# A change to a kernel

A Trainium2 kernel in Tile. Each change is traced through the code before it is run; then its result is given, and at the end why.

## The inputs

From the reference program:

~~~python
D_MODEL = 2048
BATCH = 1
SEQ = 256
DEPTH = 2
CHUNK = 64
Q_BLOCK = 128
HEAD_DIM = 128
EPS = 1e-6
A_HEADS = 6
A_DIM = A_HEADS * HEAD_DIM
B_HEADS = 6
B_Q_LORA = 512
B_KV_LORA = 256
B_NOPE = 128
B_ROPE = 64
B_V = 128
B_DIM = B_HEADS * B_V
ROPE_THETA = 10000.0
C_HEADS = 4
C_QK = 64
C_V = 2 * C_QK
C_DIM = C_HEADS * C_V
REL_BUCKETS = 32
REL_MAX_DIST = 128
D_MIX = A_DIM + B_DIM + C_DIM
IN_SIZES = (A_DIM, A_DIM, A_DIM, A_HEADS, A_DIM,
            B_Q_LORA, B_KV_LORA, B_ROPE, B_DIM,
            2 * C_HEADS * C_QK, 2 * C_HEADS * C_QK, C_DIM, C_DIM)
IN_OFFSETS = tuple(int(v) for v in np.cumsum(IN_SIZES)[:-1])
N_IN = int(sum(IN_SIZES))
kernel_name = "hybrid_fox_mla_diff_stream_encoder"
_drawn_inputs = setup_inputs
def setup_inputs(seed: int = 0) -> dict:
    key = jax.random.key(seed)
    ks = jax.random.split(key, 20)
    nrm = lambda k, shape, s: jax.random.normal(k, shape, jnp.float32) * s
    return {
        "x": nrm(ks[0], (BATCH, SEQ, D_MODEL), 1.0),
        "norm_g": 1.0 + nrm(ks[1], (DEPTH, D_MODEL), 0.02),
        "w_in": nrm(ks[2], (DEPTH, D_MODEL, N_IN), D_MODEL ** -0.5),
        "b_forget": jax.random.uniform(ks[3], (DEPTH, A_HEADS), jnp.float32, 1.0, 4.0),
        "mla_q_norm_g": 1.0 + nrm(ks[4], (DEPTH, B_Q_LORA), 0.02),
        "w_uq": nrm(ks[5], (DEPTH, B_Q_LORA, B_HEADS * (B_NOPE + B_ROPE)), B_Q_LORA ** -0.5),
        "mla_kv_norm_g": 1.0 + nrm(ks[6], (DEPTH, B_KV_LORA), 0.02),
        "w_ukv": nrm(ks[7], (DEPTH, B_KV_LORA, B_HEADS * (B_NOPE + B_V)), B_KV_LORA ** -0.5),
        "lambda_q1": nrm(ks[8], (DEPTH, C_QK), 0.1),
        "lambda_k1": nrm(ks[9], (DEPTH, C_QK), 0.1),
        "lambda_q2": nrm(ks[10], (DEPTH, C_QK), 0.1),
        "lambda_k2": nrm(ks[11], (DEPTH, C_QK), 0.1),
        "diff_subln_g": 1.0 + nrm(ks[12], (DEPTH, C_V), 0.02),
        "rel_bias": nrm(ks[13], (REL_BUCKETS, C_HEADS), 0.5),
        "w_out": nrm(ks[14], (DEPTH, D_MIX, D_MODEL), D_MIX ** -0.5),
        "final_norm_g": 1.0 + nrm(ks[15], (D_MODEL,), 0.02),
    }
def setup_inputs(seed=0):
    import zlib
    import numpy as np
    out = dict(_drawn_inputs(seed))
    spreads = {}
    factors = {'norm_g': 3.759,
     'mla_q_norm_g': 8.0,
     'mla_kv_norm_g': 8.0,
     'lambda_q1': 5.182,
     'lambda_k1': 2.682,
     'lambda_q2': 3.393,
     'lambda_k2': 4.754,
     'diff_subln_g': 8.0,
     'final_norm_g': 2.745}
    for name, (base, spread) in spreads.items():
        noise = np.random.default_rng([zlib.crc32(name.encode()), seed]).standard_normal(out[name].shape)
        drawn = base * np.exp(spread * noise) if base else spread * noise
        out[name] = __import__('jax').numpy.asarray(drawn.astype(out[name].dtype))
    for name, factor in factors.items():
        out[name] = (out[name] * factor).astype(out[name].dtype)
    return out
~~~

## The kernel

This version passes the check below.

~~~python
import math
from contextlib import ExitStack
import numpy as np
import concourse.bass as bass
import concourse.tile as tile
from concourse import mybir
from concourse._compat import with_exitstack
F32 = mybir.dt.float32
F32R = mybir.dt.float32r
I32 = mybir.dt.int32
AF = mybir.ActivationFunctionType
ALU = mybir.AluOpType
P = 128
D = 2048
S = 256
L = 2
KC = D // P
EPS = 1e-6
NA, NB, NC = 6, 6, 4
QL, KVL, ROPE = 512, 256, 64
SCALE_A = 1.0 / math.sqrt(128)
SCALE_B = 1.0 / math.sqrt(192)
SCALE_C = 1.0 / math.sqrt(64)
BIG = 1.0e30
FLT_BIG = 3.0e38
LAM_INIT = [0.8 - 0.6 * math.exp(-0.3 * l) for l in range(L)]
OFF = {}
_o = 0
for _n, _s in (("aq", 768), ("ak", 768), ("av", 768), ("af", 6), ("ag", 768), ("cq", QL), ("ckv", KVL),
               ("kr", ROPE), ("bg", 768), ("dq", 512), ("dk", 512), ("dv", 512), ("dg", 512)):
    OFF[_n] = _o
    _o += _s
NAT = {"n0": 384 + 6 + ROPE, "n1": 384, "n2": 512}
def layer_slots():
    t = ["n0"]
    t += [f"cq{i}" for i in range(4)] + [f"ckv{i}" for i in range(2)]
    for h in range(3):
        t += [f"aq{h}", f"ak{h}", f"ag{h}"]
    t += ["n1"]
    for h in range(3, 6):
        t += [f"aq{h}", f"ak{h}"] + ([f"ag{h}"] if h < 5 else ["n2", "ag5", "uqr"])
    for h in range(4):
        t += [f"dq{h}", f"dk{h}"] + ([f"dg{h}"] if h < 1 else [])
    for h in range(6):
        t += [f"uqk{h}"] + ([f"uv{h}"] if h % 2 == 0 else []) + [f"bg{h}"]
    t += ["dg1", "dg2", "dg3"]
    t += [f"wo{i}" for i in range(KC)]
    return t
def parts_of(name):
    if name in NAT:
        return [2 * NAT[name]] * 8
    if name == "uqr":
        return [2 * 384] * 2
    if name.startswith("uqk"):
        return [768]
    if name.startswith("uv"):
        return [512]
    return [1024] * 2
SLOTS = [(l, n) for l in range(L) for n in layer_slots()]
PARTS = []
_off = 0
for _l, _n in SLOTS:
    for _w in parts_of(_n):
        PARTS.append((_off, _w))
        _off += P * _w
WTOT = _off
MAXW = max(w for _, w in PARTS)
MIXED = [("a", h) for h in range(6)] + [("d", 0)] + [("b", h) for h in range(4)] + [
    ("d", 1), ("d", 2), ("b", 4), ("b", 5), ("d", 3)]
BLK = ((0, slice(0, 128)), (1, slice(128, 384)))
G0, GF, GQ, GKV, GS, NCOL = 0, 32, 48, 56, 60, 62
CMA, CMB, CID, CTR, CCO, CSI, NCST = 0, 128, 384, 512, 768, 896, 1024
@with_exitstack
def trunk(ctx: ExitStack, tc: tile.TileContext, xT, ws, cols, rows, relw, csts, oneh, out):
    nc = tc.nc
    PSUM = bass.MemoryType.PSUM
    const = ctx.enter_context(tc.tile_pool(name="const", bufs=1))
    wp = ctx.enter_context(tc.tile_pool(name="wp", bufs=1))
    ap_ = ctx.enter_context(tc.tile_pool(name="act", bufs=1))
    tp = ctx.enter_context(tc.tile_pool(name="tmp", bufs=2))
    dr = ctx.enter_context(tc.tile_pool(name="dr", bufs=1, space=bass.MemoryType.DRAM))
    pj = ctx.enter_context(tc.tile_pool(name="pj", bufs=3, space=PSUM))
    pss = ctx.enter_context(tc.tile_pool(name="pss", bufs=2, space=PSUM))
    pst = ctx.enter_context(tc.tile_pool(name="pst", bufs=1, space=PSUM))
    pso = ctx.enter_context(tc.tile_pool(name="pso", bufs=1, space=PSUM))
    psm = ctx.enter_context(tc.tile_pool(name="psm", bufs=1, space=PSUM))
    ctx.enter_context(tc.manual_schedule())
    V, A, G, T = nc.vector, nc.scalar, nc.gpsimd, nc.tensor
    RB, HB = 4, 5
    raw_t, half_t = {}, {}
    st = {"load": 0, "split": 0}
    def load_to(r):
        while st["load"] <= min(r, len(PARTS) - 1):
            i = st["load"]
            off, w = PARTS[i]
            t = wp.tile([P, MAXW], F32, tag="raw", name=f"raw{i}", bufs=RB)
            src = ws[off:off + P * w].rearrange("(p f) -> p f", p=P)
            n = 2 if i == 0 else 1
            for j in range(n):
                if i < 8:
                    load_start(i, j, n)
                c = slice(j * w // n, (j + 1) * w // n)
                nc.sync.dma_start(out=t[:, c], in_=src[:, c])
            raw_t[i] = t
            st["load"] += 1
    def split_to(j):
        while st["split"] <= min(j, len(PARTS) - 1):
            i = st["split"]
            w = PARTS[i][1]
            load_to(i)
            hi = wp.tile([P, MAXW], F32R, tag="whi", name=f"whi{i}", bufs=HB)
            lo = wp.tile([P, MAXW], F32R, tag="wlo", name=f"wlo{i}", bufs=HB)
            src = raw_t.pop(i)[:, :w]
            n = 2 if i == 0 else 1
            for j in range(n):
                if i < 8:
                    split_start(i, j, n)
                c = slice(j * w // n, (j + 1) * w // n)
                A.activation(hi[:, c], src[:, c], AF.Copy)
                V.tensor_tensor(out=lo[:, c], in0=src[:, c], in1=hi[:, c].bitcast(F32), op=ALU.subtract)
            half_t[i] = (hi, lo)
            load_to(i + RB)
            st["split"] += 1
    x0 = []
    def load_start(i, j, n):
        if i % 2 == 0 and j == 0:
            x0.append(ap_.tile([P, 4, S], F32, tag="v", name=f"x0_{i // 2}", bufs=3))
        c = slice(2 * (i % 2) + j, 2 * (i % 2) + j + 2 // n)
        nc.sync.dma_start(out=x0[-1][:, c, :], in_=xT[i // 2].rearrange("p (c t) -> p c t", c=4)[:, c, :])
    def split_start(i, j, n):
        for c in range(2 * i + j, 2 * i + j + 2 // n):
            xc = x0[i // 2][:, c % 4, :]
            X_now.chunk_hi(c, xc)
            X_now.chunk_lo(c, xc)
            X_now.square(c, xc, G, c % 2 == 1)
        if i == 3:
            G.dma_start(out=cst, in_=csts)
            G.dma_start(out=rowt, in_=rows[:, :2 * NA].to_broadcast([P, 2 * NA]))
        elif i == 7:
            G.dma_start(out=relt, in_=relw)
            G.dma_start(out=onet, in_=oneh)
    clock = [0]
    tasks = []
    def later(dt, fn):
        tasks.append((clock[0] + dt, fn))
    def tick(most=3):
        clock[0] += 1
        done = 0
        i = 0
        while i < len(tasks) and done < most:
            if tasks[i][0] <= clock[0]:
                fn = tasks.pop(i)[1]
                fn()
                done += 1
            else:
                i += 1
    nexth = [0]
    def take():
        j = nexth[0]
        nexth[0] += 1
        split_to(j)
        return half_t.pop(j)
    def after():
        split_to(nexth[0] - 1 + HB - 1)
        tick()
    colt = const.tile([P, NCOL], F32, name="colt")
    cst = const.tile([P, NCST], F32, name="cst")
    rowt = const.tile([P, 2 * NA], F32, name="rowt")
    relt = const.tile([32, NC], F32, name="relt")
    onet = ap_.tile([32, 512], F32, tag="rb", name="onet")
    lamc = const.tile([P, L], F32, name="lamc")
    A.dma_start(out=colt, in_=cols)
    epst = const.tile([P, 1], F32, name="epst")
    V.memset(epst, EPS)
    warm = tp.tile([P, 1], F32, tag="nm0", name="warm")
    V.memset(warm, 0.0)
    A.activation(warm, warm, AF.Exp)
    maskA, maskB = cst[:, CMA:CMA + 128], cst[:, CMB:CMB + 256]
    ident, tri = cst[:, CID:CID + P], cst[:, CTR:CTR + 256]
    ones = cst[:, CTR + 128:CTR + 256]
    one = cst[:, CTR + 128:CTR + 129]
    cosF = cst[:, CCO:CCO + 128].rearrange("p (q e) -> p q e", q=2)
    sinF = cst[:, CSI:CSI + 128].rearrange("p (q e) -> p q e", q=2)
    x1d = dr.tile([KC // 4, P, 1024], F32, name="x1d")
    cumd = dr.tile([NA, S], F32, name="cumd")
    reld = dr.tile([NC, P, 512], F32, name="reld")
    def load_x(l, g, eng):
        t = ap_.tile([P, 4, S], F32, tag="v", name=f"xg{l}_{g}", bufs=3)
        src = xT[g] if l == 0 else x1d[g]
        eng.dma_start(out=t, in_=src.rearrange("p (c t) -> p c t", c=4))
        return t
    def newton(y, u, v):
        V.scalar_tensor_tensor(out=u, in0=y, scalar=-0.5, in1=y, op0=ALU.mult, op1=ALU.mult)
        V.tensor_tensor(out=u, in0=u, in1=v, op=ALU.mult)
        V.scalar_tensor_tensor(out=y, in0=u, scalar=1.5, in1=y, op0=ALU.add, op1=ALU.mult)
    def rsqrt(v, n, name, eng=V):
        y = tp.tile([P, n], F32, tag="rsy", name=f"y_{name}")
        u = tp.tile([P, n], F32, tag="rsu", name=f"u_{name}")
        V.tensor_scalar(out=y.bitcast(I32), in0=v.bitcast(I32), scalar1=-0.5, scalar2=1597463007.0,
                        op0=ALU.mult, op1=ALU.add)
        for _ in range(3 if eng is V else 0):
            newton(y, u, v)
        for _ in range(0 if eng is V else 3):
            eng.tensor_tensor(out=u, in0=y, in1=y, op=ALU.mult)
            eng.tensor_tensor(out=u, in0=u, in1=v, op=ALU.mult)
            eng.tensor_scalar(out=u, in0=u, scalar1=-0.5, scalar2=1.5, op0=ALU.mult, op1=ALU.add)
            eng.tensor_tensor(out=y, in0=y, in1=u, op=ALU.mult)
        return y
    class X:
        def __init__(self, l):
            self.l = l
            self.h = ap_.tile([P, KC, 2, S], F32R, tag="h", name=f"h{l}")
            self.sq = ap_.tile([P, S], F32, tag="sqx", name=f"sqx{l}")
        def square(self, c, xc, eng, act=False):
            if c == 0:
                eng.tensor_tensor(out=self.sq, in0=xc, in1=xc, op=ALU.mult)
            else:
                t = tp.tile([P, S], F32, tag="sqt", name=f"sqt{self.l}_{c}")
                if act:
                    A.activation(t, xc, AF.Square)
                else:
                    eng.tensor_tensor(out=t, in0=xc, in1=xc, op=ALU.mult)
                eng.tensor_tensor(out=self.sq, in0=self.sq, in1=t, op=ALU.add)
        def chunk_hi(self, c, xc):
            A.activation(self.h[:, c, 0, :], xc, AF.Copy, scale=self.g(c))
        def chunk_lo(self, c, xc):
            V.scalar_tensor_tensor(out=self.h[:, c, 1, :], in0=xc, scalar=self.g(c),
                                   in1=self.h[:, c, 0, :].bitcast(F32), op0=ALU.mult, op1=ALU.subtract)
        def g(self, c):
            return colt[:, G0 + 16 * self.l + c:G0 + 16 * self.l + c + 1]
    def sums(dst, sq):
        for q in range(2):
            T.matmul(dst[:, q:q + 1], lhsT=sq[:, q * P:(q + 1) * P], rhs=one, start=True, stop=True)
    def spread(dst, col):
        n = col.shape[1]
        for q in range(n):
            T.matmul(dst[:, q * P:(q + 1) * P], lhsT=col[:, q:q + 1].to_broadcast([P, P]), rhs=ident,
                     start=True, stop=True)
    X_now = X(0)
    load_to(RB - 1)
    def rel_task():
        p = psm.tile([P, 512], F32, tag="psm", name="ps_rel")
        T.matmul(p[:NC, :], lhsT=relt, rhs=onet, start=True, stop=True)
        t = ap_.tile([NC, 512], F32, tag="v", name="relrow", bufs=3)
        A.activation(t, p[:NC, :], AF.Copy, scale=-1.0)
        G.dma_start(out=reld, in_=t.unsqueeze(1).to_broadcast([NC, P, 512]))
    def lam_task():
        lamt = ap_.tile([P, 2 * 4 * 64], F32, tag="v", name="lamt", bufs=3)
        G.dma_start(out=lamt, in_=rows[:, 2 * NA:].to_broadcast([P, 2 * 4 * 64]))
        later(4, lambda: lam_go(lamt))
    def lam_go(lamt):
        lv = lamt.rearrange("p (l k e) -> p l k e", l=L, k=4)
        for l in range(L):
            pr = tp.tile([P, 2, 64], F32, tag="junk", name=f"lampr{l}", bufs=1)
            V.tensor_tensor(out=pr[:, 0, :], in0=lv[:, l, 0, :], in1=lv[:, l, 1, :], op=ALU.mult)
            V.tensor_tensor(out=pr[:, 1, :], in0=lv[:, l, 2, :], in1=lv[:, l, 3, :], op=ALU.mult)
            sm = tp.tile([P, 2], F32, tag="lamsm", name=f"lamsm{l}", bufs=1)
            V.reduce_sum(out=sm, in_=pr, axis=mybir.AxisListType.X)
            A.activation(sm, sm, AF.Exp)
            V.tensor_tensor(out=lamc[:, l:l + 1], in0=sm[:, 0:1], in1=sm[:, 1:2], op=ALU.subtract)
            V.tensor_scalar(out=lamc[:, l:l + 1], in0=lamc[:, l:l + 1], scalar1=LAM_INIT[l], scalar2=None,
                            op0=ALU.add)
    class Layer:
        def __init__(self, l, x):
            self.l, self.x = l, x
            self.n = f"L{l}"
            self.m = ap_.tile([P, KC, 2, S], F32R, tag="m2", name=f"m{l}")
            self.mixed = set()
            self.v, self.qk, self.bias, self.sg, self.ct = {}, {}, {}, {}, {}
        def stat(self):
            p = psm.tile([P, 512], F32, tag="psm", name=f"ps_st{self.n}")
            sums(p, self.x.sq)
            v = tp.tile([P, 2], F32, tag="rsv", name=f"v_x{self.n}")
            V.tensor_scalar(out=v, in0=p[:, 0:2], scalar1=1.0 / D, scalar2=EPS, op0=ALU.mult, op1=ALU.add)
            y = rsqrt(v, 2, f"x{self.n}")
            self.rs = ap_.tile([P, 2], F32, tag="rs", name=f"rs{self.n}")
            V.tensor_copy(out=self.rs, in_=y)
            self.rsb = ap_.tile([P, S], F32, tag="rsb", name=f"rsb{self.n}")
            def go():
                p2 = psm.tile([P, 512], F32, tag="psm", name=f"ps_sp{self.n}")
                spread(p2, self.rs)
                V.tensor_copy(out=self.rsb, in_=p2[:, :S])
            return go
        def feat(self, ps, k0, n, hi, lo, wcol, src, wide=True):
            act, kc = src
            for i in range(n):
                k = k0 + i
                w = slice(wcol + i * P, wcol + (i + 1) * P)
                first, last = k == 0, k == kc - 1
                if wide:
                    T.matmul(ps, lhsT=hi[:, w], rhs=act[:, k, :, :].rearrange("p s t -> p (s t)"), start=first,
                             stop=False)
                    T.matmul(ps[:, S:], lhsT=lo[:, w], rhs=act[:, k, 0, :], start=False, stop=last)
                else:
                    T.matmul(ps, lhsT=hi[:, w], rhs=act[:, k, 0, :], start=first, stop=False)
                    T.matmul(ps, lhsT=hi[:, w], rhs=act[:, k, 1, :], start=False, stop=False)
                    T.matmul(ps, lhsT=lo[:, w], rhs=act[:, k, 0, :], start=False, stop=last)
        def natural(self, pq, k0, n, hi, lo, width, src):
            act, kc = src
            for i in range(n):
                k = k0 + i
                w = slice(i * width, (i + 1) * width)
                for q in pq:
                    t = slice(q * P, (q + 1) * P)
                    T.matmul(pq[q][:, :width], lhsT=act[:, k, 0, t], rhs=hi[:, w], start=(k == 0), stop=False)
                    T.matmul(pq[q][:, :width], lhsT=act[:, k, 0, t], rhs=lo[:, w], start=False, stop=False)
                    T.matmul(pq[q][:, :width], lhsT=act[:, k, 1, t], rhs=hi[:, w], start=False, stop=(k == kc - 1))
        def run(self, name):
            src = (self.x.h, KC)
            if name in NAT:
                w = NAT[name]
                pool, tag = (pss, "pss") if name == "n0" else (pj, "pj")
                pq = {q: pool.tile([P, 512], F32, tag=tag, name=f"pj{self.n}{name}_{q}") for q in range(2)}
                for j in range(8):
                    hi, lo = take()
                    self.natural(pq, 2 * j, 2, hi, lo, w, src)
                    after()
                if name == "n0":
                    later(4, lambda: self.post_n0(pq))
                else:
                    getattr(self, "post_" + name)(pq)
            elif name == "uqr":
                pq = {q: pj.tile([P, 512], F32, tag="pj", name=f"pj{self.n}{name}_{q}") for q in range(2)}
                for j in range(2):
                    hi, lo = take()
                    self.natural(pq, 2 * j, 2, hi, lo, 384, self.cqs)
                    after()
                self.post_uqr(pq)
            elif name.startswith("uqk"):
                h = int(name[3:])
                hi, lo = take()
                ps = pj.tile([P, 512], F32, tag="pj", name=f"pj{self.n}uq{h}")
                self.feat(ps[:, :S], 0, 4, hi, lo, 0, self.cqs, False)
                self.feat(ps[:, S:], 0, 2, hi, lo, 512, self.ckvs, False)
                after()
                self.qk["b", h] = qk = ap_.tile([P, 2 * S], F32, tag="qk", name=f"qk{self.n}b{h}", bufs=2)
                V.tensor_tensor(out=qk, in0=ps, in1=self.rb, op=ALU.mult)
                later(1, lambda: self.split("b", h, 2))
            elif name.startswith("uv"):
                h = int(name[2:])
                hi, lo = take()
                ps = pj.tile([P, 512], F32, tag="pj", name=f"pj{self.n}uv{h}")
                for q in range(2):
                    self.natural({q: ps[:, q * S:(q + 1) * S]}, 0, 2, hi, lo, 2 * P, self.ckvs)
                after()
                t = ap_.tile([P, 2, 2 * P], F32, tag="v", name=f"v{self.n}b{h}", bufs=3)
                for q in range(2):
                    A.activation(t[:, q, :], ps[:, q * S:(q + 1) * S], AF.Copy, scale=self.rkv[:, q:q + 1])
                self.v["b", h], self.v["b", h + 1] = (t, 0), (t, 1)
            else:
                ps = pj.tile([P, 512], F32, tag="pj", name=f"pj{self.n}{name}")
                wo = name.startswith("wo")
                if wo:
                    src = (self.m, KC)
                wide = (self.l, name) != (L - 1, f"wo{KC - 1}")
                for j in range(2):
                    while wo and not self.mixed.issuperset(range(8 * j + 8)):
                        tick(4)
                    hi, lo = take()
                    self.feat(ps if wide else ps[:, :S], 8 * j, 8, hi, lo, 0, src, wide)
                    after()
                kind = name.rstrip("0123456789")
                getattr(self, "post_" + kind)(int(name[len(kind):]), ps)
        def whole(self, ps):
            t = tp.tile([P, S], F32, tag="half", name=f"t{self.n}{ps.name}")
            A.activation(t, ps[:, S:], AF.Copy)
            V.tensor_tensor(out=t, in0=ps[:, :S], in1=t, op=ALU.add)
            return t
        def post_v(self, pq, grp, h0, n, rs):
            t = ap_.tile([P, 2, n * P], F32, tag="v", name=f"v{self.n}{grp}{h0}", bufs=3)
            for q in range(2):
                A.activation(t[:, q, :], pq[q][:, :n * P], AF.Copy, scale=rs[:, q:q + 1])
            for i in range(n):
                self.v[grp, h0 + i] = (t, i)
        def post_n0(self, pq):
            n, l = self.n, self.l
            z = tp.tile([P, 2, NA], F32, tag="fz", name=f"fz{n}", bufs=1)
            for q in range(2):
                V.scalar_tensor_tensor(out=z[:, q, :], in0=pq[q][:, 384:390], scalar=self.rs[:, q:q + 1],
                                       in1=rowt[:, NA * l:NA * (l + 1)], op0=ALU.mult, op1=ALU.add)
            kx = tp.tile([P, 2, ROPE], F32, tag="gt", name=f"kx{n}", bufs=1)
            self.post_v(pq, "a", 0, 3, self.rs)
            for q in range(2):
                A.activation(kx[:, q, :], pq[q][:, 390:454], AF.Copy, scale=self.rs[:, q:q + 1])
            e = tp.tile([P, 2, NA], F32, tag="fe", name=f"fe{n}", bufs=1)
            lf = tp.tile([P, 2, NA], F32, tag="lf", name=f"lf{n}", bufs=1)
            V.scalar_tensor_tensor(out=e, in0=z, scalar=-1.0, in1=z, op0=ALU.mult, op1=ALU.max)
            def logs():
                A.activation(e, e, AF.Exp, scale=-1.0)
                A.activation(e, e, AF.Ln, bias=1.0)
                later(1, lambda: V.scalar_tensor_tensor(out=lf, in0=z, scalar=0.0, in1=e, op0=ALU.min,
                                                        op1=ALU.subtract))
                later(3, cums)
            kp = tp.tile([P, 2, 192], F32, tag="qb", name=f"kp{n}", bufs=1)
            G.memset(kp, 0.0)
            b = tp.tile([P, 2, ROPE], F32, tag="junk", name=f"kb{n}", bufs=1)
            G.tensor_tensor(out=b[:, :, 0:32], in0=kx[:, :, 32:64], in1=sinF[:, :, 0:32], op=ALU.mult)
            G.tensor_tensor(out=b[:, :, 32:64], in0=kx[:, :, 0:32], in1=sinF[:, :, 32:64], op=ALU.mult)
            G.tensor_tensor(out=kx, in0=kx, in1=cosF, op=ALU.mult)
            G.tensor_tensor(out=kp[:, :, 64:128], in0=kx, in1=b, op=ALU.add)
            def cums():
                p = psm.tile([P, 512], F32, tag="psm", name=f"ps_cum{n}")
                T.matmul(p[:NA, 0:S], lhsT=lf[:, 0, :], rhs=tri, start=True, stop=False)
                T.matmul(p[:NA, P:S], lhsT=lf[:, 1, :], rhs=tri[:, 0:P], start=False, stop=True)
                c = tp.tile([NA, S], F32, tag="m", name=f"cumr{n}")
                V.tensor_copy(out=c, in_=p[:NA, 0:S])
                G.dma_start(out=cumd, in_=c)
                self.cum_rows(0)
                later(2, cumq)
            def cumq():
                p = psm.tile([P, 512], F32, tag="psm", name=f"ps_cuq{n}")
                T.matmul(p[:, 0:NA], lhsT=tri[:, 0:P], rhs=lf[:, 0, :], start=True, stop=True)
                T.matmul(p[:, NA:2 * NA], lhsT=ones, rhs=lf[:, 0, :], start=True, stop=False)
                T.matmul(p[:, NA:2 * NA], lhsT=tri[:, 0:P], rhs=lf[:, 1, :], start=False, stop=True)
                self.cumq = ap_.tile([P, 2, NA], F32, tag="cumq", name=f"cumq{n}")
                V.tensor_copy(out=self.cumq.rearrange("p q h -> p (q h)"), in_=p[:, 0:2 * NA])
            def keyT():
                p = psm.tile([P, 512], F32, tag="psm", name=f"ps_krT{n}")
                for q in range(2):
                    T.transpose(p[:, q * P:(q + 1) * P], kp[:, q, 64:192], ident)
                    T.transpose(p[:, S + q * P:S + (q + 1) * P], kp[:, q, 0:128], ident)
                p = p.rearrange("p (a t) -> p a t", a=2)
                self.krT = ap_.tile([P, 2, P], F32, tag="krT", name=f"krT{n}")
                self.krh = ap_.tile([P, 2, S], F32R, tag="krh", name=f"krh{n}")
                self.krl = ap_.tile([P, 2, S], F32R, tag="krl", name=f"krl{n}")
                A.activation(self.krT, p[:, :, 0:P], AF.Copy)
                A.activation(self.krh, p, AF.Copy)
                V.tensor_tensor(out=self.krl, in0=p, in1=self.krh.bitcast(F32), op=ALU.subtract)
            later(2, logs)
            later(6, keyT)
        def cum_rows(self, h):
            self.cumb = ap_.tile([P, 3, S], F32, tag="big", name=f"cumb{self.n}{h}")
            G.dma_start(out=self.cumb, in_=cumd[h:h + 3].unsqueeze(0).to_broadcast([P, 3, S]))
        def post_n1(self, pq):
            self.post_v(pq, "a", 3, 3, self.rs)
        def post_n2(self, pq):
            self.post_v(pq, "d", 0, 4, self.rs)
        def post_q(self, grp, h, ps, scale):
            self.qk[grp, h] = qk = ap_.tile([P, 2 * S], F32, tag="qk", name=f"qk{self.n}{grp}{h}", bufs=2)
            V.scalar_tensor_tensor(out=qk[:, :S], in0=self.whole(ps), scalar=-scale, in1=self.rsb,
                                   op0=ALU.mult, op1=ALU.mult)
        def post_k(self, grp, h, ps):
            V.tensor_tensor(out=self.qk[grp, h][:, S:], in0=self.whole(ps), in1=self.rsb, op=ALU.mult)
            later(1, lambda: self.split(grp, h, 1))
        def split(self, grp, h, dt):
            qk = self.qk.pop((grp, h))
            hi = ap_.tile([P, 384], F32R, tag="qkhi", name=f"qkhi{self.n}{grp}{h}", bufs=2)
            lo = ap_.tile([P, 384], F32R, tag="qklo", name=f"qklo{self.n}{grp}{h}", bufs=2)
            A.activation(hi, qk[:, P:], AF.Copy)
            V.tensor_tensor(out=lo, in0=qk[:, P:], in1=hi.bitcast(F32), op=ALU.subtract)
            later(dt, lambda: self.scores(grp, h, qk, hi, lo))
        def post_aq(self, h, ps):
            later(1, lambda: self.decay(h))
            self.post_q("a", h, ps, SCALE_A)
        def post_ak(self, h, ps):
            self.post_k("a", h, ps)
        def relative(self, h):
            self.bias["d", h] = b = tp.tile([P, 384], F32, tag="dec", name=f"rel{self.n}{h}")
            base = reld[:]
            for c0, n, first in ((0, 128, 255), (128, 256, 127)):
                G.dma_start(out=b[:, c0:c0 + n],
                            in_=bass.AP(base.tensor, base.offset + h * P * 512 + first, [[511, P], [1, n]]))
            G.memset(b[0:64, 64:128], BIG)
            G.memset(b[0:64, 320:384], BIG)
        def post_dq(self, h, ps):
            self.relative(h)
            self.post_q("d", h, ps, SCALE_C)
        def post_dk(self, h, ps):
            self.post_k("d", h, ps)
        def gate(self, grp, h, ps):
            g = tp.tile([P, S], F32, tag="g", name=f"g{self.n}{grp}{h}")
            V.tensor_tensor(out=g, in0=self.whole(ps), in1=self.rsb, op=ALU.mult)
            def curve():
                t = tp.tile([P, S], F32, tag="gt", name=f"gt{self.n}{grp}{h}", bufs=1)
                A.activation(t, g, AF.Tanh, scale=0.5)
                later(1, lambda: go(t))
            def go(t):
                s = ap_.tile([P, S], F32, tag="sg", name=f"sg{self.n}{grp}{h}", bufs=3)
                V.scalar_tensor_tensor(out=s, in0=t, scalar=1.0, in1=g, op0=ALU.add, op1=ALU.mult)
                self.sg[grp, h] = s
                if grp == "d":
                    self.join(h)
            later(1, curve)
        def post_ag(self, h, ps):
            self.gate("a", h, ps)
        def post_bg(self, h, ps):
            self.gate("b", h, ps)
        def post_dg(self, h, ps):
            self.gate("d", h, ps)
        def join(self, h):
            if h in self.ct and ("d", h) in self.sg:
                self.mix(MIXED.index(("d", h)), self.ct.pop(h), 0.5 * (1.0 - LAM_INIT[self.l]), self.sg.pop(("d", h)))
        def mix(self, c, o, scale, s):
            m = tp.tile([P, S], F32, tag="m", name=f"m{self.n}{c}")
            V.scalar_tensor_tensor(out=m, in0=o, scalar=scale, in1=s, op0=ALU.mult, op1=ALU.mult)
            def split():
                A.activation(self.m[:, c, 0, :], m, AF.Copy)
                G.tensor_tensor(out=self.m[:, c, 1, :], in0=m, in1=self.m[:, c, 0, :].bitcast(F32),
                                op=ALU.subtract)
                self.mixed.add(c)
            later(1, split)
        def latent(self, i, ps, first, last, name, gcol):
            if i == 0:
                h = ap_.tile([P, 4 if name == "cq" else 2, 2, S], F32R, tag=name, name=f"{name}{self.n}")
                sq = ap_.tile([P, S], F32, tag="sqx" if name == "cq" else "ckvsq", name=f"{name}sq{self.n}")
                self.lat = getattr(self, "lat", {})
                self.lat[name] = (h, sq)
            h, sq = self.lat[name]
            t = tp.tile([P, S], F32, tag="g", name=f"lt{self.n}{name}{i}")
            V.tensor_tensor(out=t, in0=self.whole(ps), in1=self.rsb, op=ALU.mult)
            g = colt[:, gcol + i:gcol + i + 1]
            later(1, lambda: A.activation(h[:, i, 0, :], t, AF.Copy, scale=g))
            later(2, lambda: V.scalar_tensor_tensor(out=h[:, i, 1, :], in0=t, scalar=g,
                                                    in1=h[:, i, 0, :].bitcast(F32), op0=ALU.mult, op1=ALU.subtract))
            if i == 0:
                G.tensor_tensor(out=sq, in0=t, in1=t, op=ALU.mult)
            else:
                u = tp.tile([P, S], F32, tag="sqt", name=f"ls{self.n}{name}{i}")
                G.tensor_tensor(out=u, in0=t, in1=t, op=ALU.mult)
                G.tensor_tensor(out=sq, in0=sq, in1=u, op=ALU.add)
        def post_cq(self, i, ps):
            self.latent(i, ps, i == 0, i == 3, "cq", GQ + 4 * self.l)
        def post_ckv(self, i, ps):
            self.latent(i, ps, i == 0, i == 1, "ckv", GKV + 2 * self.l)
            if i == 1:
                self.cqs, self.ckvs = (self.lat["cq"][0], 4), (self.lat["ckv"][0], 2)
                later(6, self.latstat)
        def latstat(self):
            n = self.n
            p = psm.tile([P, 512], F32, tag="psm", name=f"ps_ls{n}")
            sums(p[:, 0:2], self.lat["cq"][1])
            sums(p[:, 2:4], self.lat["ckv"][1])
            v = tp.tile([P, 4], F32, tag="rsv4", name=f"v_l{n}", bufs=1)
            V.tensor_scalar(out=v[:, 0:2], in0=p[:, 0:2], scalar1=1.0 / QL, scalar2=EPS, op0=ALU.mult, op1=ALU.add)
            V.tensor_scalar(out=v[:, 2:4], in0=p[:, 2:4], scalar1=1.0 / KVL, scalar2=EPS, op0=ALU.mult, op1=ALU.add)
            y = rsqrt(v, 4, f"l{n}")
            self.rl = ap_.tile([P, 4], F32, tag="rl", name=f"rl{n}")
            V.tensor_scalar(out=self.rl[:, 0:2], in0=y[:, 0:2], scalar1=-SCALE_B, scalar2=None, op0=ALU.mult)
            V.tensor_copy(out=self.rl[:, 2:4], in_=y[:, 2:4])
            self.rqs, self.rkv = self.rl[:, 0:2], self.rl[:, 2:4]
            def go():
                p2 = psm.tile([P, 512], F32, tag="psm", name=f"ps_lb{n}")
                spread(p2, self.rl)
                self.rb = ap_.tile([P, 2 * S], F32, tag="rb", name=f"rb{n}")
                A.activation(self.rb, p2, AF.Copy)
            later(2, go)
        def post_uqr(self, pq):
            n = self.n
            self.qrT = ap_.tile([P, 3, P], F32, tag="big", name=f"qrT{n}")
            self.qrh = ap_.tile([P, 3, P], F32R, tag="qrh", name=f"qrh{n}")
            self.qrl = ap_.tile([P, 3, P], F32R, tag="qrl", name=f"qrl{n}")
            for q in range(2):
                qx = tp.tile([P, NB, ROPE], F32, tag="s1", name=f"qx{n}{q}")
                A.activation(qx.rearrange("p h e -> p (h e)"), pq[q][:, :384], AF.Copy, scale=self.rqs[:, q:q + 1])
                b = tp.tile([P, NB, ROPE], F32, tag="qb", name=f"qb{n}{q}", bufs=1)
                G.tensor_tensor(out=b[:, :, 0:32], in0=qx[:, :, 32:64],
                                in1=sinF[:, q, 0:32].unsqueeze(1).to_broadcast([P, NB, 32]), op=ALU.mult)
                G.tensor_tensor(out=b[:, :, 32:64], in0=qx[:, :, 0:32],
                                in1=sinF[:, q, 32:64].unsqueeze(1).to_broadcast([P, NB, 32]), op=ALU.mult)
                G.tensor_tensor(out=qx, in0=qx, in1=cosF[:, q, :].unsqueeze(1).to_broadcast([P, NB, ROPE]),
                                op=ALU.mult)
                G.tensor_tensor(out=qx, in0=qx, in1=b, op=ALU.add)
                def go(q=q, qx=qx):
                    p = psm.tile([P, 512], F32, tag="psm", name=f"ps_qr{n}{q}")
                    for i in range(3):
                        T.transpose(p[:, i * P:(i + 1) * P], qx[:, 2 * i:2 * i + 2, :].rearrange("p h e -> p (h e)"),
                                    ident)
                    p = p[:, :384].rearrange("p (i t) -> p i t", i=3)
                    A.activation(self.qrh if q else self.qrT, p, AF.Copy)
                    if q:
                        V.tensor_tensor(out=self.qrl, in0=p, in1=self.qrh.bitcast(F32), op=ALU.subtract)
                later(4 + q, go)
        def decay(self, h):
            self.bias["a", h] = b = tp.tile([P, 384], F32, tag="dec", name=f"dec{self.n}{h}")
            cq = [self.cumq[:, t, h:h + 1] for t in range(2)]
            rows = self.cumb[:, h % 3, :]
            for o, t, k in ((0, 0, 0), (256, 1, 128)):
                V.scalar_tensor_tensor(out=b[:, o:o + P], in0=rows[:, k:k + P], scalar=cq[t], in1=maskA,
                                       op0=ALU.subtract, op1=ALU.add)
            V.tensor_scalar(out=b[:, P:2 * P], in0=rows[:, 0:P], scalar1=cq[1], scalar2=None, op0=ALU.subtract)
            if h == 2:
                self.cum_rows(3)
        def scores(self, grp, h, qk, hi, lo):
            n = f"{self.n}{grp}{h}"
            rows = [slice(0, 64), slice(64, 128)] if grp == "d" else [slice(0, P)]
            if grp == "b":
                bias = (maskB[:, P:], maskB)
            else:
                b = self.bias.pop((grp, h))
                bias = [b[:, c] for _, c in BLK]
            ss, ms = [], []
            for i, r in enumerate(rows):
                ps = pss.tile([P, 512], F32, tag="pss", name=f"pss{n}_{i}")
                prods = [(0, qk[r, 0:P], qk[r, S:S + P])]
                for a, b in ((hi, hi), (hi, lo), (lo, hi)):
                    prods.append((1, a[r, 0:P], b[r, P:384]))
                if grp == "b":
                    prods.insert(1, (0, self.qrT[:, h // 2, :], self.krT[:, h % 2, :]))
                    for a, b in ((self.qrh, self.krh), (self.qrh, self.krl), (self.qrl, self.krh)):
                        prods.append((1, a[:, h // 2, :], b[:, h % 2, :]))
                for j, (t, a, b) in enumerate(prods):
                    T.matmul(ps[:, BLK[t][1]], lhsT=a, rhs=b, start=(j == 0 or prods[j - 1][0] != t),
                             stop=(j + 1 == len(prods) or prods[j + 1][0] != t))
                s = tp.tile([P, 384], F32, tag=f"s{i}", name=f"s{n}_{i}")
                m = tp.tile([P, 2], F32, tag=f"nm{i}", name=f"nm{n}_{i}")
                for t, c in BLK:
                    V.tensor_tensor_reduce(out=s[:, c], in0=ps[:, c], in1=bias[t], scale=1.0, scalar=FLT_BIG,
                                           op0=ALU.add, op1=ALU.min, accum_out=m[:, t:t + 1])
                ss.append(s)
                ms.append(m)
            later(1, lambda: self.exps(grp, h, ss, ms))
        def exps(self, grp, h, ss, ms):
            e = tp.tile([P, 4], F32, tag="es", name=f"es{self.n}{grp}{h}")
            for i, (s, m) in enumerate(zip(ss, ms)):
                for t, c in BLK:
                    A.activation(s[:, c], s[:, c], AF.Exp, bias=m[:, t:t + 1], scale=-1.0,
                                 accum_out=e[:, 2 * i + t:2 * i + t + 1])
            later(1, lambda: self.norms(grp, h, ss, e))
        def norms(self, grp, h, ss, e):
            n = 2 * len(ss)
            r = tp.tile([P, 4], F32, tag="r", name=f"r{self.n}{grp}{h}")
            V.reciprocal(out=r[:, :n], in_=e[:, :n])
            s = ss[0]
            if grp == "d":
                s2 = ss[1]
                V.tensor_scalar(out=r[:, 2:4], in0=r[:, 2:4], scalar1=lamc[:, self.l:self.l + 1], scalar2=None,
                                op0=ALU.mult)
                for t, c in BLK:
                    V.tensor_scalar(out=s2[:, c], in0=s2[:, c], scalar1=r[:, 2 + t:3 + t], scalar2=None, op0=ALU.mult)
            for t, c in BLK:
                if grp == "d":
                    V.scalar_tensor_tensor(out=s[:, c], in0=s[:, c], scalar=r[:, t:t + 1], in1=s2[:, c],
                                           op0=ALU.mult, op1=ALU.subtract)
                else:
                    V.tensor_scalar(out=s[:, c], in0=s[:, c], scalar1=r[:, t:t + 1], scalar2=None, op0=ALU.mult)
            later(2, lambda: self.turn(grp, h, s))
        def turn(self, grp, h, s):
            n = f"{self.n}{grp}{h}"
            p = pst.tile([P, 512], F32, tag="pst", name=f"pst{n}")
            for i in range(3):
                T.transpose(p[:, i * P:(i + 1) * P], s[:, i * P:(i + 1) * P], ident)
            w = tp.tile([P, 384], F32, tag="w", name=f"w{n}")
            A.activation(w, p[:, :384], AF.Copy)
            later(2, lambda: self.values(grp, h, w))
        def values(self, grp, h, w):
            n = f"{self.n}{grp}{h}"
            if grp != "d" and (grp, h) not in self.sg:
                return later(1, lambda: self.values(grp, h, w))
            vt, i = self.v.pop((grp, h))
            v0, v1 = vt[:, 0, i * P:(i + 1) * P], vt[:, 1, i * P:(i + 1) * P]
            o = pso.tile([P, 512], F32, tag="pso", name=f"pso{n}")
            if grp != "d":
                T.matmul(o[:, 0:S], lhsT=v0, rhs=w[:, 0:S], start=True, stop=False)
                T.matmul(o[:, P:S], lhsT=v1, rhs=w[:, S:384], start=False, stop=True)
                self.mix(MIXED.index((grp, h)), o[:, 0:S], 0.5, self.sg.pop((grp, h)))
                return
            T.matmul(o[:, 0:P], lhsT=w[:, 0:P], rhs=v0, start=True, stop=True)
            T.matmul(o[:, P:S], lhsT=w[:, P:S], rhs=v0, start=True, stop=False)
            T.matmul(o[:, P:S], lhsT=w[:, S:384], rhs=v1, start=False, stop=True)
            if h == 0:
                self.ssd = ap_.tile([P, NC, 2], F32, tag="ssd", name=f"ssd{self.n}")
            c = ap_.tile([P, S], F32, tag="cn", name=f"cn{n}", bufs=2)
            A.activation(c, o[:, 0:S], AF.Copy)
            for t in range(2):
                j = tp.tile([P, P], F32, tag="junk", name=f"junk{n}{t}", bufs=1)
                A.activation(j, o[:, t * P:(t + 1) * P], AF.Square, accum_out=self.ssd[:, h, t:t + 1])
            def inverse():
                v = tp.tile([P, 2], F32, tag="rsv", name=f"v_d{n}")
                V.tensor_scalar(out=v, in0=self.ssd[:, h, :], scalar1=1.0 / 128, scalar2=EPS,
                                op0=ALU.mult, op1=ALU.add)
                y = rsqrt(v, 2, f"d{n}", G)
                later(2, lambda: scale(y))
            def scale(y):
                for t in range(2):
                    V.tensor_scalar(out=c[:, t * P:(t + 1) * P], in0=c[:, t * P:(t + 1) * P], scalar1=y[:, t:t + 1],
                                    scalar2=None, op0=ALU.mult)
                later(1, go)
            def go():
                p = psm.tile([P, 512], F32, tag="psm", name=f"psc{n}")
                for t in range(2):
                    T.transpose(p[:, t * P:(t + 1) * P], c[:, t * P:(t + 1) * P], ident)
                ct = ap_.tile([P, S], F32, tag="ct", name=f"ct{n}", bufs=4)
                A.activation(ct, p[:, 0:S], AF.Copy, scale=colt[:, GS + self.l:GS + self.l + 1])
                self.ct[h] = ct
                self.join(h)
            later(1, inverse)
        def begin_out(self):
            self.xg = {}
            if self.l + 1 < L:
                self.xn = X(self.l + 1)
            else:
                self.fin = ap_.tile([P, KC, S], F32, tag="h", name="fin")
                self.xn = None
                self.fsq = ap_.tile([P, S], F32, tag="sqx", name="fsq")
            for g in range(2):
                self.xg[g] = load_x(self.l, g, G)
        def post_wo(self, c, ps):
            g, i = divmod(c, 4)
            if i == 0 and g + 2 < 4:
                self.xg[g + 2] = load_x(self.l, g + 2, G)
            xc = self.xg[g][:, i, :]
            if self.xn is not None or c < KC - 1:
                V.tensor_tensor(out=xc, in0=self.whole(ps), in1=xc, op=ALU.add)
            else:
                V.tensor_tensor(out=xc, in0=ps[:, :S], in1=xc, op=ALU.add)
            if self.xn is not None:
                self.xn.square(c, xc, G)
                later(1, lambda: self.xn.chunk_hi(c, xc))
                later(2, lambda: self.xn.chunk_lo(c, xc))
                if i == 3:
                    G.dma_start(out=x1d[g].rearrange("p (c t) -> p c t", c=4), in_=self.xg[g])
            else:
                if c == 1:
                    t = tp.tile([P, 1], F32, tag="nm0", name="early")
                    A.activation(t, epst, AF.Sqrt)
                A.activation(self.fin[:, c, :], xc, AF.Copy, scale=colt[:, GF + c:GF + c + 1])
                if c == 0:
                    G.tensor_tensor(out=self.fsq, in0=xc, in1=xc, op=ALU.mult)
                    return
                t = tp.tile([P, S], F32, tag="sqt", name=f"fsq{c}")
                if c < KC - 1:
                    G.tensor_tensor(out=t, in0=xc, in1=xc, op=ALU.mult)
                    G.tensor_tensor(out=self.fsq, in0=self.fsq, in1=t, op=ALU.add)
                else:
                    V.tensor_tensor(out=t, in0=xc, in1=xc, op=ALU.mult)
                    self.fsq = (self.fsq, t)
        def finish(self):
            ps = [psm.tile([P, 512], F32, tag="psm", name="ps_fin0"), pso.tile([P, 512], F32, tag="pso", name="ps_fin1")]
            a, b = self.fsq
            for last, sq in ((False, a), (True, b)):
                for q in range(2):
                    T.matmul(ps[q][:, 0:1], lhsT=sq[:, q * P:(q + 1) * P], rhs=one, start=not last, stop=last)
            v = tp.tile([P, 2], F32, tag="rsv", name="v_fin")
            y = tp.tile([P, 2], F32, tag="rsy", name="y_fin")
            u = tp.tile([P, 2], F32, tag="rsu", name="u_fin")
            for q in range(2):
                A.activation(y[:, q:q + 1], ps[q][:, 0:1], AF.Sqrt, scale=1.0 / D, bias=epst)
                V.tensor_scalar(out=v[:, q:q + 1], in0=ps[q][:, 0:1], scalar1=1.0 / D, scalar2=EPS,
                                op0=ALU.mult, op1=ALU.add)
            V.reciprocal(out=y, in_=y)
            newton(y, u, v)
            rb = psm.tile([P, 512], F32, tag="psm", name="ps_finb")
            spread(rb, y)
            c = 0
            for g, n in enumerate((1, 2, 2, 2, 2, 2, 2, 3)):
                f = self.fin[:, c:c + n, :]
                V.tensor_tensor(out=f, in0=f, in1=rb[:, :S].unsqueeze(1).to_broadcast([P, n, S]), op=ALU.mult)
                (A if g % 2 else nc.sync).dma_start(out=out[c:c + n].rearrange("c p t -> p c t"), in_=f)
                c += n
    for l in range(L):
        lay = Layer(l, X_now)
        go = []
        later(9, lambda: go.append(lay.stat()))
        later(10, lambda: go.pop()())
        if l == 0:
            later(15, lam_task)
            later(21, rel_task)
        for name in layer_slots():
            if name == "wo0":
                lay.begin_out()
            lay.run(name)
        X_now = lay.xn
    lay.finish()
def _t5_buckets(rel):
    starts = np.array([8, 12, 16, 23, 32, 46, 64, 91])
    n = np.abs(rel)
    large = 7 + np.searchsorted(starts, n, side="right")
    return (rel > 0) * 16 + np.where(n < 8, n, large)
def _constants():
    f = np.float32
    c = np.zeros((P, NCST), f)
    p = np.arange(P)
    k1 = np.arange(128)
    k2 = np.arange(256)
    c[:, CMA:CMA + 128] = np.where(k1[None] > p[:, None], f(BIG), f(0))
    c[:, CMB + 128:CMB + 256] = np.where(k1[None] // 64 > p[:, None] // 64, f(BIG), f(0))
    c[:, CID:CID + 128] = np.eye(P, dtype=f)
    c[:, CTR:CTR + 256] = (k2[None] >= p[:, None])
    inv = (f(10000.0) ** (-np.arange(32, dtype=f) / f(32))).astype(f)
    for q in range(2):
        ang = (p + 128 * q).astype(f)[:, None] * inv[None]
        co, si = np.cos(ang).astype(f), np.sin(ang).astype(f)
        c[:, CCO + 64 * q:CCO + 64 * (q + 1)] = np.concatenate([co, co], 1)
        c[:, CSI + 64 * q:CSI + 64 * (q + 1)] = np.concatenate([-si, si], 1)
    one = np.zeros((32, 512), f)
    b = _t5_buckets(np.arange(511) - 255)
    one[b, np.arange(511)] = 1
    return c, one
def _pack(w_in, w_uq, w_ukv, w_out):
    def blocks(w, c0, n):
        return w[:, c0:c0 + n].reshape(-1, P, n).transpose(1, 0, 2)
    parts = []
    for l, name in SLOTS:
        wi, uq, ukv = w_in[l], w_uq[l], w_ukv[l]
        wo = w_out[l].reshape(KC, P, D)[[{"a": 0, "b": 6, "d": 12}[g] + h for g, h in MIXED]].reshape(D, D)
        if name == "n0":
            w = np.concatenate([blocks(wi, OFF["av"], 384), blocks(wi, OFF["af"], 6), blocks(wi, OFF["kr"], 64)], 2)
        elif name == "n1":
            w = blocks(wi, OFF["av"] + 384, 384)
        elif name == "n2":
            w = blocks(wi, OFF["dv"], 512)
        elif name == "uqr":
            w = uq.reshape(QL, NB, 192)[:, :, 128:].reshape(4, P, 384).transpose(1, 0, 2)
        elif name.startswith("uqk"):
            h = int(name[3:])
            w = np.concatenate([blocks(uq, 192 * h, 128).reshape(P, 512), blocks(ukv, 256 * h, 128).reshape(P, 256)], 1)
        elif name.startswith("uv"):
            h = int(name[2:])
            w = np.concatenate([blocks(ukv, 256 * i + 128, 128) for i in (h, h + 1)], 2)
        else:
            kind = name.rstrip("0123456789")
            i = int(name[len(kind):])
            w = blocks(wo, P * i, P) if kind == "wo" else blocks(wi, OFF[kind] + P * i, P)
        w = w.reshape(P, -1)
        at = 0
        for tot in parts_of(name):
            parts.append(w[:, at:at + tot].reshape(-1))
            at += tot
    return np.concatenate(parts)
def kernel(**inputs):
    import concourse.bacc as _bacc
    from concourse.bass_utils import run_bass_kernel_spmd as _run
    i = {k: np.asarray(v) for k, v in inputs.items()}
    def col(a, n):
        return a.reshape(-1, n, P).transpose(2, 0, 1).reshape(P, -1)
    cst, one = _constants()
    arrays = {
        "xT": np.ascontiguousarray(i["x"][0].T.reshape(4, 4, P, S).transpose(0, 2, 1, 3).reshape(4, P, 4 * S)),
        "ws": _pack(i["w_in"], i["w_uq"], i["w_ukv"], i["w_out"]),
        "cols": np.ascontiguousarray(np.concatenate([
            col(i["norm_g"], 16), col(i["final_norm_g"], 16), col(i["mla_q_norm_g"], 4), col(i["mla_kv_norm_g"], 2),
            col(i["diff_subln_g"], 1)], 1)),
        "rows": np.ascontiguousarray(np.concatenate([
            i["b_forget"].reshape(-1),
            np.stack([i["lambda_q1"], i["lambda_k1"], i["lambda_q2"], i["lambda_k2"]], 1).reshape(-1)])[None]),
        "relw": np.ascontiguousarray(i["rel_bias"]),
        "csts": cst,
        "oneh": one,
    }
    nc = _bacc.Bacc("TRN2", target_bir_lowering=False, num_devices=1)
    args = {n: nc.dram_tensor(f"in_{n}", a.shape, mybir.dt.from_np(a.dtype), kind="ExternalInput").ap()
            for n, a in arrays.items()}
    out = nc.dram_tensor("out_x", (KC, P, S), F32, kind="ExternalOutput").ap()
    with tile.TileContext(nc) as tc:
        trunk(tc, out=out, **args)
    r = _run(nc, [{f"in_{n}": a for n, a in arrays.items()}], core_ids=[0])
    y = r.results[0]["out_x"]
    return np.ascontiguousarray(y.reshape(D, S).T)[None]
~~~

## The check

Each version is built for the chip and then run in the instruction-level simulator with its race detector on. The run must end, and the outputs must be finite and agree with the reference within bounds. A version can fail by a data race, a semaphore race, a deadlock, NaN or inf, wrong values, a read of memory that it has not written, or a refusal by the build. The simulator fills memory that was never written with NaN and refuses most reads of bytes that still belong to an earlier tile. Tile gives a tile its slot at its first write; tiles of one tag take their slots in the order in which the code first writes them, while other ready work may be reordered; a deadlock over slots is found when the kernel is built. The race detector takes semaphore waits and drains, with what follows from them, as order. Queue order serves between TensorE's matmuls and transposes, except in the row-tile case below; on another engine it does not order a compute instruction's write after an earlier compute instruction's read, whatever the distance. It also counts as data races, when nothing orders them, two engines on one PSUM bank and 32-partition quadrant, reads included; two matmuls from different row tiles of one tiling mode into one bank and quadrant; and two Pool instructions in which different Q7 cores both read or both write the same 16 partitions, the cores being counted from each operand's start partition. A wait on an engine's compute instruction covers its earlier compute instructions. Most reads of SBUF or PSUM bytes last written under another tensor's name are refused, padding included.

## Change 1, to the kernel above

~~~diff
--- before.py
+++ after.py
@@ -118,21 +118,33 @@
                 c = slice(j * w // n, (j + 1) * w // n)
                 A.activation(hi[:, c], src[:, c], AF.Copy)
                 V.tensor_tensor(out=lo[:, c], in0=src[:, c], in1=hi[:, c].bitcast(F32), op=ALU.subtract)
+            if 8 <= i < 13:
+                square_start(i - 8)
             half_t[i] = (hi, lo)
             load_to(i + RB)
             st["split"] += 1
-    x0 = []
+    x0 = ap_.tile([P, KC, S], F32, tag="m2", name="x0")
     def load_start(i, j, n):
-        if i % 2 == 0 and j == 0:
-            x0.append(ap_.tile([P, 4, S], F32, tag="v", name=f"x0_{i // 2}", bufs=3))
         c = slice(2 * (i % 2) + j, 2 * (i % 2) + j + 2 // n)
-        nc.sync.dma_start(out=x0[-1][:, c, :], in_=xT[i // 2].rearrange("p (c t) -> p c t", c=4)[:, c, :])
+        nc.sync.dma_start(out=x0[:, 4 * (i // 2):4 * (i // 2) + 4, :][:, c, :],
+                          in_=xT[i // 2].rearrange("p (c t) -> p c t", c=4)[:, c, :])
+    sq4 = []
+    def square_start(i):
+        if i < 4:
+            sq4.append(ap_.tile([P, 4, S], F32, tag="v", name=f"sq0_{i}", bufs=3))
+            A.activation(sq4[i], x0[:, 4 * i:4 * i + 4, :], AF.Square)
+            if i % 2:
+                V.tensor_tensor(out=sq4[i - 1], in0=sq4[i - 1], in1=sq4[i], op=ALU.add)
+        else:
+            a = sq4[0]
+            V.tensor_tensor(out=a, in0=a, in1=sq4[2], op=ALU.add)
+            V.tensor_tensor(out=a[:, 0:2, :], in0=a[:, 0:2, :], in1=a[:, 2:4, :], op=ALU.add)
+            V.tensor_tensor(out=X_now.sq, in0=a[:, 0, :], in1=a[:, 1, :], op=ALU.add)
     def split_start(i, j, n):
         for c in range(2 * i + j, 2 * i + j + 2 // n):
-            xc = x0[i // 2][:, c % 4, :]
+            xc = x0[:, c, :]
             X_now.chunk_hi(c, xc)
             X_now.chunk_lo(c, xc)
-            X_now.square(c, xc, G, c % 2 == 1)
         if i == 3:
             G.dma_start(out=cst, in_=csts)
             G.dma_start(out=rowt, in_=rows[:, :2 * NA].to_broadcast([P, 2 * NA]))
@@ -170,6 +182,11 @@
     onet = ap_.tile([32, 512], F32, tag="rb", name="onet")
     lamc = const.tile([P, L], F32, name="lamc")
     A.dma_start(out=colt, in_=cols)
+    idle = tp.tile([P, 384], F32R, tag="qb", name="idle", bufs=1)
+    V.memset(idle.bitcast(F32), 0.0)
+    ps_idle = psm.tile([P, 512], F32, tag="psm", name="ps_idle")
+    for i in range(9):
+        T.matmul(ps_idle[:, :384], lhsT=idle[:, :P], rhs=idle, start=True, stop=True)
     epst = const.tile([P, 1], F32, name="epst")
     V.memset(epst, EPS)
     warm = tp.tile([P, 1], F32, tag="nm0", name="warm")
@@ -211,15 +228,12 @@
             self.l = l
             self.h = ap_.tile([P, KC, 2, S], F32R, tag="h", name=f"h{l}")
             self.sq = ap_.tile([P, S], F32, tag="sqx", name=f"sqx{l}")
-        def square(self, c, xc, eng, act=False):
+        def square(self, c, xc, eng):
             if c == 0:
                 eng.tensor_tensor(out=self.sq, in0=xc, in1=xc, op=ALU.mult)
             else:
                 t = tp.tile([P, S], F32, tag="sqt", name=f"sqt{self.l}_{c}")
-                if act:
-                    A.activation(t, xc, AF.Square)
-                else:
-                    eng.tensor_tensor(out=t, in0=xc, in1=xc, op=ALU.mult)
+                eng.tensor_tensor(out=t, in0=xc, in1=xc, op=ALU.mult)
                 eng.tensor_tensor(out=self.sq, in0=self.sq, in1=t, op=ALU.add)
         def chunk_hi(self, c, xc):
             A.activation(self.h[:, c, 0, :], xc, AF.Copy, scale=self.g(c))
~~~

### Trace

1. Hunks in order.
 - `split_to` calls `square_start(i - 8)` for parts 8 to 12.
 - `x0` becomes one `[P, KC, S]` F32 tile, tag `m2`, in place of four `v` tiles. The load DMAs index into it.
 - `square_start` adds four `[P, 4, S]` tiles under tag `v` (bufs=3), squares them on ScalarE and adds them on VectorE into `X_now.sq` (tag `sqx`).
 - `split_start` reads `x0[:, c, :]` and no longer squares.
 - `idle` (tag `qb`, F32R) gets a memset, and nine matmuls write `ps_idle` (tag `psm`).
 - `square` loses `act`.

2. Load indices. Part 0 has n=2: j=0 gives `c = slice(0, 1)` and j=1 gives `slice(1, 2)`, inside chunks 0:4. Part 1 gives `slice(2, 4)`. Part 2 gives group 1, `slice(0, 2)`, chunks 4 and 5. Part 7 gives group 3, `slice(2, 4)`, chunks 14 and 15. The source keeps `xT[i // 2]` with the same c. All 16 chunks are written once. `split_start` for part i reads chunks 2i and 2i+1, and `load_to(i)` stands above it in `split_to`, so each chunk's DMA is emitted before its readers. Tile places the DMA semaphore waits.

3. Space. `x0` takes 16*256*4 = 16384 bytes, while `m2` is already sized by `m` at 32768. `sq0_i` is 4096 bytes, the size of the old `x0_i` under `v`. `idle` is 1536 bytes, and `kp` (2*192*4) and `qb` (6*64*4) are both 1536. `ps_idle` is one bank of `psm`. No tag grows.

4. Does sharing `m2` (one slot) between `x0` and layer 0's `m` block anything? `m` is created in `Layer.__init__` but first written in `mix`'s `split()`. `x0`'s last reader is `square_start(3)`, at part 11. `mix` for head a0 needs `ak0`, after 8 n0 parts, 8 cq, 4 ckv, 2 aq0 and 2 ak0, so past part 23. Every `x0` reader is emitted well before that first write, so the slot is released by earlier instructions. `m` is later read by the `wo` matmuls only under `self.mixed.issuperset(...)`, and everywhere on bytes it wrote itself, so `x0`'s leftover bytes are not read through it.

5. Four tiles in three `v` slots. Part 8: `sq0_0`. Part 9: `sq0_1`, then `sq4[0] += sq4[1]`, the last access of `sq0_1`. Part 10: `sq0_2`. Part 11: `sq0_3` needs a slot while `sq0_0` and `sq0_2` live; the slot of `sq0_1` comes free once that VectorE add finishes. The ScalarE square waits for an earlier VectorE add, and that add waits only for the squares of parts 8 and 9. No cycle arises. `i % 2` gives i=3: `sq4[2] += sq4[3]`.
 Part 12 takes the else branch: a += `sq4[2]`, then the four chunk columns fold to two, then to `X_now.sq`. The result sums 16 squares, each once: 4 tiles by 4 chunks.

6. Is `X_now.sq` ready before `stat`? `after()` runs `split_to(nexth - 1 + 4)` and then `tick()`. After part 0, splits reach 4 and the clock is 1. After part 7, splits reach 11 and the clock is 8. After part 8, splits reach 12, so `square_start(4)` is emitted, and then the clock becomes 9 and `stat` (due at 9) runs. The margin is zero trips, but the order inside `after()` is right: `split_to` stands before `tick`. `sums` therefore reads a written tile. `X_now` is still `X(0)`, since it is rebound only after the layer loop body.

7. `sqx` next goes to the latent cq sum, first written in `post_cq(0)` after part 9, clock 10. The `sums` matmuls of clock 9 are emitted before it, so its slot release has its readers behind it. `rsb` is still written at clock 10, before `post_cq` reads it.

8. Later `v` users: `post_n0` was queued at clock 8 with delay 4, so it runs at 12, after part 12's last read of `sq0_0` (clock 9). `lamt` comes at 15 and `relrow` at 21. By then all four square tiles are finished with. The old `x0` tiles no longer hold `v` slots.

9. Engine rules for the squares: ScalarE `Square` SBUF to SBUF on `[P, 4, 256]`; VectorE adds with both inputs from partition 0, hence one quadrant. The in-place adds use identical patterns. `a[:, 0:2]` and `a[:, 2:4]` do not overlap. Same-engine read-after-write hazards get Tile's semaphores. GpSimd no longer touches the first square sum, which removes work without removing a wait that others used: `X_now.sq` gets its own dependency from VectorE to TensorE.

10. `idle`. The memset writes 384 words through `bitcast(F32)`, and the matmul reads the same tile as F32R: lhsT 128 columns, rhs 384, output `[P, 384]` F32, 1536 bytes inside one 2 KiB bank. K=M=128 is legal. The memset comes first, so nothing uninitialised is read. Zero needs no rounding. Could the builder demand that an F32R operand be produced by an instruction with F32R output? Elsewhere F32R tiles are written as F32R, so this is the first one written through F32. The Trainium skill does not say that such a rule exists; it stays an open risk of the build.

11. `ps_idle`. Nine `start=True` writes by one engine to one region, full row tile each: TensorE queue order covers them, and the skill's PSUM page says that `first_mm` overwrites data while clearing the bits. Nobody reads the bank. The next `psm` tile, `ps_stL0`, starts its own groups with `start=True` and reads only columns 0:2, which it wrote. `kp` later reuses `qb` after the idle matmuls, by way of the slot release.

12. `square` without `act`: the remaining caller is `self.xn.square(c, xc, G)`, three arguments, which matches. `x0` and `sq4` are bound before `load_to(RB - 1)` makes the first call. `X_now` is bound there too.

13. Weighing. The riskiest new access is the read of `X_now.sq` at clock 9, closed by `split_to(...)` before `tick()` in `after()`; the `v` rotation is closed by the add at part 9. What remains is a possible build objection to the F32 memset feeding F32R matmuls, with no printed line or page supporting it. The version is expected to pass.

Verdict before the run: it passes the check (chance of passing: 77 in 100).

### Result

The version deadlocked.

~~~text
DeadlockException: Deadlock detected!
Tile raw17_465 (needed by I-466, InstDMACopy from kernel.py::103) is waiting for a slot of tag 'raw' of pool 'wp' (bufs=4); all of that tag's slots are held by raw13_334, raw14_359, raw15_404, raw16_442.
Tile sqx0_115 (needed by I-441, InstTensorTensor from kernel.py::142) is waiting for a slot of tag 'sqx' of pool 'act' (bufs=1); all of that tag's slots are held by cqsqL0_411.
If the tiles on a line above must be live at the same time, raise bufs= for their tag or give some of them another tag.
  line 858, in kernel: with tile.TileContext(nc) as tc:
~~~

## Trying a fix

The message says that I-441, a tensor_tensor, needs the only `sqx` slot for sqx0, and that cqsqL0 holds it. I-441 is the last add of `square_start(4)`. Step 6 puts that call after part 8, but in `split_to` the inner `for j in range(n)` overwrites the bound j. The first `take()` splits parts 0 and 1; each `after()` then splits one part, so the one after part k splits part k+2. Part 12 comes after part 10, behind `post_cq(0)` (cqsqL0) and behind `stat` at clock 9, whose `sums` reads sqx0. raw17 in I-466 is likely a consequence: raw13's readers stand behind I-441. The line `if 8 <= i < 13` set it off. The last fold must come by part 10. Shifting the five calls to parts 6 to 10 supplies this; renaming the inner j would reorder the whole weight stream.

~~~diff
--- before.py
+++ after.py
@@ -119,6 +119,6 @@
                 A.activation(hi[:, c], src[:, c], AF.Copy)
                 V.tensor_tensor(out=lo[:, c], in0=src[:, c], in1=hi[:, c].bitcast(F32), op=ALU.subtract)
-            if 8 <= i < 13:
-                square_start(i - 8)
+            if 6 <= i < 11:
+                square_start(i - 6)
             half_t[i] = (hi, lo)
             load_to(i + RB)
~~~

Part 10 is split in the `after()` of part 8, before its `tick()`, so sqx0 is written ahead of `stat` at clock 9 and of cqsqL0. Groups 0 to 3 of `x0` are squared at parts 6 to 9, and the loads of group 3 belong to parts 6 and 7, already emitted. The three `v` slots rotate as before and no space is added. The F32 memset under F32R matmuls, and anything hidden behind the deadlock, remain the risk. Chance of passing: 85 in 100.

The patched version passed the check.

The run confirms that folding at part 10 clears the deadlock. That the first write of `sqx0` now stands ahead of `stat` follows from the order of the calls in `after()`. A simulator pass settles nothing about the chip. The patch cures the fault, adds no order beyond need and keeps the whole change. The try's "would reorder the whole weight stream" is wrong: renaming the inner `j` keeps the order of the parts and, from the split of part 3 on, emits splits and loads earlier relative to the matmuls.

## Why change 1 failed

Tiles of a one-slot tag are first written in code order, so `sqx0` has to wait for the release of `cqsqL0`. That needs `latstat`, which needs weights behind the stopped stream. Separately, a read emitted before its tile's first write gets no wait for it; `sums` was such a read. Before the change `X_now.square` ran with parts 0 to 7, finishing before the tick to clock 6.

On a chip. The build stops while the instructions are being ordered, so no program exists and nothing reaches a chip.

The trace in hindsight. Step 6 failed: "After part 0, splits reach 4 and the clock is 1" took the argument of `split_to` as the count reached. Run by hand, the loop has split parts 0 to 2 after part 0 and 0 to 10 after part 8. The "zero" margin was two trips missing.

Step 7 had `post_cq(0)` right, after part 9, but took the write of `sqx0` as earlier. Step 8's last read of `sq0_0` comes just before the tick to clock 11, not 9; its conclusion that `post_n0` at 12 comes later still stands. Step 13 closed its riskiest access with the same wrong count.

Step 9's claim that `X_now.sq` gets its own dependency from VectorE to TensorE is false as well, since the write comes after the read. That second fault was never reported by a run; in the patched version the write comes first. The objection to the F32 memset that step 10 left open did not arise there either.

To carry over. When work is moved to a later trip of a prefetch helper, run that helper's loop by hand, inner variables that reuse the bound's name included. Then compare the clock of the moved first write with its reader and with the next tile's first write in the same one-slot tag.
